# A change to a kernel

A Trainium2 kernel in Tile. Each change is traced through the code before it is run; then its result is given, and at the end why.

## The inputs

From the reference program:

~~~python
D_MODEL = 1024
BATCH = 1
SEQ = 256
DEPTH = 1
D_MIX = 512
N_BRANCH = 3
GLA_HEADS = 4
GLA_DK = 64
GLA_DV = 128
GLA_RANK = 16
GLA_TAU = 16.0
GLA_CHUNK = 64
POOL_WINDOWS = (2, 4, 8, 16)
POOL_GROUPS = 4
POOL_GC = D_MIX // POOL_GROUPS
MOBA_HEADS = 8
MOBA_DH = D_MIX // MOBA_HEADS
MOBA_BLOCK = 256
MOBA_TOPK = 3
MOBA_QBLOCK = 128
D_FF = -(-8 * D_MODEL // (3 * 256)) * 256
EPS = 1e-6
NEG = -1e30
IN_SIZES = (GLA_HEADS * GLA_DK, GLA_HEADS * GLA_DK, GLA_HEADS * GLA_DV, GLA_RANK,
            GLA_HEADS * GLA_DV, D_MIX, D_MIX, D_MIX, D_MIX, N_BRANCH * D_MODEL)
D_IN = sum(IN_SIZES)
D_FF_2 = 2816
HEAD_DIM = 64
NSA_HEADS = 8
NSA_KV_GROUPS = 2
NSA_HPG = NSA_HEADS // NSA_KV_GROUPS
CMP_BLOCK = 32
CMP_STRIDE = 16
CMP_HIDDEN = 256
SEL_BLOCK = 64
SEL_TOP_N = 16
SEL_Q_BLOCK = 64
WINDOW = 512
WIN_Q_BLOCK = 128
FOX_HEADS = 8
FOX_Q_BLOCK = 128
MEM_LEN = 256
MEM_HEADS = 4
MEM_HEAD_DIM = D_MODEL // MEM_HEADS
NUM_BUCKETS = 32
MAX_DISTANCE = 128
RMS_EPS = 1e-6
def setup_inputs(seed=0):
    out = dict(first_inputs(seed))
    for name, value in second_inputs(seed + 1).items():
        if name != "x":
            out[name + "_2"] = value
    return out
def setup_inputs(seed=0):
    import zlib
    import numpy as np
    out = dict(_drawn_inputs(seed))
    spreads = {}
    factors = {'gla_b_g': 2.933,
     'ffn1_norm_2': 8.0,
     'mix_norm_2': 8.0,
     'cmp_pos_k_2': 8.0,
     'cmp_pos_v_2': 3.42,
     'mem_q_norm_2': 8.0,
     'mem_kv_norm_2': 8.0,
     'ffn2_norm_2': 23.991,
     'final_norm_2': 8.378}
    for name, (base, spread) in spreads.items():
        noise = np.random.default_rng([zlib.crc32(name.encode()), seed]).standard_normal(out[name].shape)
        drawn = base * np.exp(spread * noise) if base else spread * noise
        out[name] = __import__('jax').numpy.asarray(drawn.astype(out[name].dtype))
    for name, factor in factors.items():
        out[name] = (out[name] * factor).astype(out[name].dtype)
    return out
~~~

## The kernel

This version passes the check below. Parts that the changes do not touch are left out, as marked.

~~~python
from contextlib import ExitStack
import numpy as np
import concourse.bacc as bacc
import concourse.bass as bass
import concourse.tile as tile
from concourse import mybir
from concourse.bass_utils import run_bass_kernel_spmd
F32 = mybir.dt.float32
F32R = mybir.dt.float32r
U32 = mybir.dt.uint32
AF = mybir.ActivationFunctionType
OP = mybir.AluOpType
AX = mybir.AxisListType
PSUM = bass.MemoryType.PSUM
T = 256
D = 1024
KD = D // 128
# ... lines 18 to 20 left out
WT = 2080
WB = 7
GLA_SLOTS = (128, 1, 2, 4, 8, 16, 32, 64, 129)
NCMP = 15
# ... lines 25 to 30 left out
def shape_constants():
# ... lines 32 to 62 left out
    cols = np.concatenate([np.arange(128), np.arange(256)])[None, :]
# ... lines 64 to 68 left out
    ohr = np.zeros((33, 384), f)
    dist = 255 - y
    ohr[t5_bucket(dist), y] = dist >= 0
    ohr[32] = np.where(dist < 0, NEG, 0)
    c["oh_tok"] = ohr
    xx = np.arange(512)
    dist = xx - 256
    ohb = np.zeros((33, 512), f)
    ohb[t5_bucket(dist), xx] = dist >= 0
    ohb[32] = np.where(dist < 0, NEG, 0)
    c["oh_cmp"] = ohb
    tt = (np.arange(2)[None, :, None] * 128 + p[:, None, None])
# ... lines 81 to 86 stand in the diff
    return c
def build(nc, tc, I, out, stop=None, taps=None):
    es = ExitStack()
    with es:
        _build(nc, tc, I, out, es, stop, taps or {})
def _build(nc, tc, I, out, es, stop, taps):
    P = lambda name, bufs=1, **kw: es.enter_context(tc.tile_pool(name=name, bufs=bufs, **kw))
    wp = P("w")
    cp = P("c")
    xp = P("x")
    hp = P("h")
    sm = P("s")
    pacc = P("pacc", space=PSUM)
    psc = P("psc", space=PSUM)
    dp = P("dram", space=bass.MemoryType.DRAM)
    mm = nc.tensor.matmul
    vec, act, pool = nc.vector, nc.scalar, nc.gpsimd
# ... lines 104 to 106 left out
    def dram2(x):
        return x[0] if len(x.shape) == 3 else x
    def bcast(x, n, off=0, parts=128):
        return bass.AP(tensor=x.tensor, offset=x.offset + off, ap=[[0, parts], [1, n]])
    ident = cp.tile([128, 128], F32, name="ident")
    half = cp.tile([128, 1], F32, name="half")
    one = cp.tile([128, 1], F32, name="one")
    vec.memset(half, -0.5)
# ... lines 115 to 132 stand in the diff
            m = na * b
            H = wp.tile([128, WT // 2], F32R, name="wh", tag="wh", bufs=WB)
            L = wp.tile([128, WT // 2], F32R, name="wl", tag="wl", bufs=WB)
            r = raw[:, a0 * b:a0 * b + m]
            views = [(H[:, :m], L[:, :m], r)]
            if pairs:
                hv, lv = [w[:, :m].rearrange("p (a j g d) -> p a j g d", a=na, j=4, g=2) for w in (H, L)]
                rv = r.rearrange("p (a g j d) -> p a g j d", a=na, g=2, j=4)
                views = [(hv[:, :, :, g], lv[:, :, :, g], rv[:, :, g]) for g in range(2)]
            for hv, lv, rv in views:
                act.activation(hv, rv, AF.Copy)
                vec.tensor_tensor(lv, rv, hv.bitcast(F32), op=OP.subtract)
            parts.append((a0, na, H[:, :m].rearrange("p (a b) -> p a b", a=na),
                          L[:, :m].rearrange("p (a b) -> p a b", a=na)))
        return parts
    def wsubs(w, c0, n, K=KD, pairs=False):
        w = dram2(w)
        ks = min(K, WT // n)
        if K % ks:
            ks = K // 2
        v = w.rearrange("(k p) n -> p k n", p=128)
        return [(k0 + a0, na, H, L) for k0 in range(0, K, ks)
                for a0, na, H, L in split(v[:, k0:k0 + ks, c0:c0 + n], ks, n, pairs)]
    def mm3(ps, lh, ll, rh, rl, first, last):
        mm(ps, lh, rh, start=first, stop=False)
        mm(ps, lh, rl, start=False, stop=False)
        mm(ps, ll, rh, start=False, stop=last)
    def acc(n=512):
        return pacc.tile([128, 512], F32, name="acc", tag="acc", bufs=4)
    def tok_half(subs, n, hT, t, off=0):
        ps = acc()
        hH, hL = hT
        tot = sum(s[1] for s in subs)
        ts = slice(t * 128, t * 128 + 128)
        for k0, ks, H, L in subs:
# ... lines 168 to 172 left out
    def tok(w, c0, n, hT, evac, K=KD, subs=None):
        subs = subs or wsubs(w, c0, n, K)
        for t in range(2):
            evac(t, tok_half(subs, n, hT, t))
        return subs
    def stat(subs, sel, hT):
        ps = acc()
        hH, hL = hT
        tot = sum(s[1] for s in subs)
        for k0, ks, H, L in subs:
            for k in range(ks):
                kk = k0 + k
                mm3(ps[:, :256], sel(H[:, k]), sel(L[:, k]), hH[:, kk, :], hL[:, kk, :], kk == 0, kk == tot - 1)
        return ps[:, :256]
    def cols(j):
        return lambda w: w[:, j * 128:j * 128 + 128]
# ... lines 189 to 192 left out
        pool.tensor_tensor(r2, r, half.to_broadcast([128, m]), op=OP.pow)
        return r2
    def hl_from(ps, H, L, scale=None):
        if scale is None:
            act.activation(H, ps, AF.Copy)
            vec.tensor_tensor(L, ps, H.bitcast(F32), op=OP.subtract)
        else:
            act.activation(H, ps, AF.Copy, scale=scale)
            vec.scalar_tensor_tensor(L, ps, scale, H.bitcast(F32), op0=OP.mult, op1=OP.subtract)
    def tp_bank():
        return psc.tile([128, 512], F32, name="tp", tag="tp", bufs=2)
    def transposed(src, t, H, L, k0=0, scale=None):
        n = src.shape[-1] // 128
        for g in range(0, n, 4):
            tp = tp_bank()
            for k in range(4):
                nc.tensor.transpose(tp[:, k * 128:k * 128 + 128], src[:, (g + k) * 128:(g + k + 1) * 128], ident)
            ts = slice(t * 128, t * 128 + 128)
            hl_from(tp.rearrange("p (k t) -> p k t", k=4), H[:, k0 + g:k0 + g + 4, ts], L[:, k0 + g:k0 + g + 4, ts],
                    scale)
    def hT_tiles(k=KD):
        return (hp.tile([128, k, T], F32R, name="hH", tag="h8", bufs=4),
                hp.tile([128, k, T], F32R, name="hL", tag="h8", bufs=4))
    def small_T(ap, n):
        return (ap.tile([128, 4, T], F32R, name="oH", tag="oT", bufs=n),
                ap.tile([128, 4, T], F32R, name="oL", tag="oT", bufs=n))
    def junk(shape, name):
        return sm.tile(shape, F32, name=name, tag="junk", bufs=3)
    def wide(name):
        return hp.tile([128, 2, D], F32, name=name, tag="h8", bufs=4)
    def norm_half(src, nw, t, hT):
        sq = junk([128, D], "sq")
        ss = sm.tile([128, 1], F32, name="ss", tag="ss", bufs=4)
        act.activation(sq, src, AF.Square, accum_out=ss)
        r = rstd_of(ss, D)
        y = junk([128, D], "y")
        vec.scalar_tensor_tensor(y, src, r, nw, op0=OP.mult, op1=OP.mult)
        transposed(y, t, hT[0], hT[1])
    def norm_hT(src, nw):
        hT = hT_tiles()
        for t in range(2):
            norm_half(src[:, t], nw, t, hT)
        return hT
    def post_norm(t, ps, nw):
        ss = sm.tile([128, 2], F32, name="ss2", tag="ss2", bufs=4)
        for c in range(2):
            jk = junk([128, 512], "jk")
            act.activation(jk, ps[c], AF.Square, accum_out=ss[:, c:c + 1])
        s1 = sm.tile([128, 1], F32, name="s1", tag="ss", bufs=4)
        vec.tensor_tensor(s1, ss[:, 0:1], ss[:, 1:2], op=OP.add)
        r = rstd_of(s1, D)
        y = junk([128, D], "py")
        for c in range(2):
            cs = slice(c * 512, c * 512 + 512)
            vec.scalar_tensor_tensor(y[:, cs], ps[c], r, nw[:, cs], op0=OP.mult, op1=OP.mult)
# ... lines 248 to 258 stand in the diff
                H = fp.tile([128, nk, T], F32R, name="pH%d" % c0)
                L = fp.tile([128, nk, T], F32R, name="pL%d" % c0)
                pT.append((H, L))
                sg = wsubs(wg, c0, n)
# ... lines 263 to 281 stand in the diff
            s0 = 0
            for gsz in groups:
                subs = [(2 * s + a0, na, H, L) for s in range(s0, s0 + gsz)
                        for a0, na, H, L in split(v[:, 2 * s:2 * s + 2, :], 2, D)]
                s0 += gsz
                for t in range(2):
                    ts = slice(t * 128, t * 128 + 128)
                    for c in range(2):
                        cs = slice(c * 512, c * 512 + 512)
                        for k0, ks, H, L in subs:
                            for k in range(ks):
                                kk = k0 + k
# ... lines 294 to 299 stand in the diff
        ps = [[None, None], [None, None]]
        subs = [wsubs(w, c * 512, 512) for c in range(2)]
        for c in range(2):
            for t in range(2):
                ps[t][c] = tok_half(subs[c], 512, hT, t)
        for t in range(2):
            post(t, ps[t])
    def add_half(scale):
        def post(t, ps):
            for c in range(2):
                cs = slice(c * 512, c * 512 + 512)
                vec.scalar_tensor_tensor(x[:, t, cs], ps[c], scale, x[:, t, cs], op0=OP.mult, op1=OP.add)
        return post
    def heads_attn(ap, q, k, v, bias, n=8):
        o = [acc(), acc()]
        sums = ap.tile([128, 2, 8], F32, name="sums", tag="sums", bufs=2)
        for h in range(n):
# ... lines 317 to 322 left out
            nm = ap.tile([128, 2], F32, name="nm", tag="nm", bufs=3)
# ... lines 324 to 327 left out
            tp = tp_bank()
# ... lines 329 to 340 left out
    def log_sigmoid(ap, z, n, tag):
        m = junk([128, 2, n], "lsm")
        vec.scalar_tensor_tensor(m, z, -1.0, z, op0=OP.mult, op1=OP.min)
        act.activation(m, m, AF.Exp)
        act.activation(m, m, AF.Ln, bias=one)
        vec.scalar_tensor_tensor(m, z, 0.0, m, op0=OP.min, op1=OP.subtract)
        return m
    def gated(ap, m, th, y, first):
        if first:
            vec.scalar_tensor_tensor(m, th, 1.0, y, op0=OP.add, op1=OP.mult)
        else:
            tmp = junk([128, 512], "gtmp")
            vec.scalar_tensor_tensor(tmp, th, 1.0, y, op0=OP.add, op1=OP.mult)
            pool.tensor_tensor(m, m, tmp, op=OP.add)
    def block1_mixer():
        hT = norm_hT(x, nw0)
        w_in = I["w_in"]
        with tc.tile_pool(name="b1", bufs=1) as ap, ExitStack() as gs:
            gp = gs.enter_context(tc.tile_pool(name="b1g", bufs=1))
            lev_f = wp.tile([128, WT], F32, name="levf", tag="raw", bufs=3)[:, :9 * 128]
            nc.gpsimd.dma_start(lev_f, I["levels"])
# ... lines 362 to 378 stand in the diff
            ps = stat(sub, cols(0), hT)
            vec.tensor_copy(g1[0:16], ps[0:16])
            z = junk([128, 2, 256], "z")
            for t in range(2):
                ps = psc.tile([128, 512], F32, name="lg", tag="tp", bufs=2)
                mm(ps[:, :256], g1[:, t * 128:t * 128 + 128], wg2, start=True, stop=True)
                act.activation(z[:, t], ps[:, :256], AF.Copy)
            g = log_sigmoid(gp, z, 256, "g")
            gH = gp.tile([128, 2, 256], F32R, name="gH")
            gL = gp.tile([128, 2, 256], F32R, name="gL")
            hl_from(g, gH, gL)
            gq = gp.tile([128, 2, T], F32, name="gq")
            gk = gp.tile([128, 2, T], F32, name="gk")
            sub = wsubs(w_in, 0, 512)
# ... lines 393 to 399 left out
            def ev(t, ps):
                act.activation(gv[:, t], ps, AF.Copy)
            tok(w_in, 512, 512, hT, ev)
            AT = gp.tile([128, 4, 3, 128], F32, name="AT")
            for j in range(2):
                f = wide("f").rearrange("p a (s t) -> p a s t", s=8)
                for t in range(2):
                    for c in range(2):
# ... lines 408 to 411 left out
                        act.activation(f[:, t, c * 4:c * 4 + 4].rearrange("p s t -> p (s t)"), ps, AF.Exp,
                                       scale=1.0 / 16.0)
# ... lines 414 to 419 left out
                for e in range(2):
                    h = 2 * j + e
                    rs = slice(e * 64, e * 64 + 64)
                    dg = psc.tile([128, 512], F32, name="dg", tag="sc", bufs=2)
                    for t in range(2):
                        ts = slice(t * 128, t * 128 + 128)
# ... lines 426 to 430 left out
                    for t in range(2):
                        lp = psc.tile([128, 512], F32, name="lp", tag="sc", bufs=2)
                        for i in range(7):
# ... lines 434 to 436 left out
                            mm(lp[:, i * 64:i * 64 + 64], kf[rs, t, sl], up, start=True, stop=True)
# ... lines 438 to 442 left out
            sr = gp.tile([128, 2, 512], F32, name="sr")
            def ev(t, ps):
                th = junk([128, 512], "th")
                act.activation(th, ps, AF.Tanh, scale=0.5)
                vec.scalar_tensor_tensor(sr[:, t], th, 1.0, ps, op0=OP.add, op1=OP.mult)
# ... lines 448 to 454 stand in the diff
                    hs = slice(h * 128, h * 128 + 128)
                    if t == 0:
                        mm(o[:, hs], AT[:, h, 0], gv[:, 0, hs], start=True, stop=True)
                    else:
                        mm(o[:, hs], AT[:, h, 2], gv[:, 0, hs], start=True, stop=False)
                        mm(o[:, hs], AT[:, h, 1], gv[:, 1, hs], start=False, stop=True)
                sq = junk([128, 4, 128], "osq")
                act.activation(sq.rearrange("p h d -> p (h d)"), o, AF.Square)
                ss = gp.tile([128, 4], F32, name="gss", tag="gss", bufs=2)
                vec.tensor_reduce(ss, sq, axis=AX.X, op=OP.add)
                r = rstd_of(ss, 128, 4)
                ya = junk([128, 512], "ya")
                for h in range(4):
                    hs = slice(h * 128, h * 128 + 128)
                    vec.scalar_tensor_tensor(ya[:, hs], o[:, hs], r[:, h:h + 1], sr[:, t, hs], op0=OP.mult,
# ... lines 470 to 477 stand in the diff
            nc.gpsimd.dma_start(band, I["band"].rearrange("p (g n) -> p g n", g=4))
            nc.gpsimd.dma_start(pw, I["pool_w"][0].rearrange("g c d -> c g d"))
            psl = bp.tile([128, 4], F32, name="psl")
            with nc.allow_non_contiguous_dma("small vector"):
                nc.gpsimd.dma_start(psl, I["pool_scale"][0].rearrange("(g p) -> p g", p=128))
            u = junk([128, 2, 512], "u")
# ... lines 484 to 490 stand in the diff
                mm(ps[:, 0:256], u[:, 0, cs], band[:, g, 0:256], start=True, stop=False)
                mm(ps[:, 128:256], u[:, 1, cs], band[:, g, 256:384], start=False, stop=True)
                pg = junk([128, 256], "pg")
                vec.tensor_copy(pg, ps[:, 0:256])
                ps2 = psc.tile([128, 512], F32, name="pl2", tag="tp", bufs=2)
                mm(ps2[:, 0:256], pw[:, g], pg, start=True, stop=True)
                hl_from(ps2[:, 0:256], ob[0][:, g], ob[1][:, g], psl[:, g:g + 1])
            mq = bp.tile([128, 4, T], F32, name="mq")
            mk = bp.tile([128, 4, T], F32, name="mk")
            sub = wsubs(w_in, 2064, 512)
# ... lines 501 to 503 left out
            sub = wsubs(w_in, 2576, 512)
            for j in range(4):
                ps = stat(sub, cols(j), hT)
                vec.tensor_copy(mk[:, j], ps)
            mv = bp.tile([128, 2, 512], F32, name="mv")
            def ev(t, ps):
                act.activation(mv[:, t], ps, AF.Copy)
            tok(w_in, 3088, 512, hT, ev)
            def bias(h, s, sc):
                vec.scalar_tensor_tensor(s, dist, -(2.0 ** -(h + 1)), sc[:, :384], op0=OP.mult, op1=OP.add)
            rs = lambda h: slice((h % 2) * 64, (h % 2) * 64 + 64)
            o, sums = heads_attn(bp, lambda h: mq[rs(h), h // 2], lambda h: mk[rs(h), h // 2],
# ... lines 516 to 522 stand in the diff
                                  rc[:, t, :, None].to_broadcast([128, 8, 64]), op=OP.mult)
# ... lines 524 to 552 stand in the diff
            nc.gpsimd.dma_start(tb[0:32], I["rel_bias_table_2"])
            oht = junk([33, 384], "oht")
            nc.gpsimd.dma_start(oht, I["oh_tok"])
            ohc = junk([33, 512], "ohc")
            nc.gpsimd.dma_start(ohc, I["oh_cmp"])
            dr = dp.tile([8, 128, 384], F32, name="dr")
            db = dp.tile([8, 512], F32, name="db")
            for oh, n in ((oht, 384), (ohc, 512)):
                ps = tp_bank()
                mm(ps[0:8, :n], tb, oh, start=True, stop=True)
                rr = junk([8, 512], "rr")
                vec.tensor_copy(rr[:, :n], ps[0:8, :n])
                if n == 384:
# ... lines 566 to 572 stand in the diff
            for h in range(8):
                nc.gpsimd.dma_start(bT[h * 15:h * 15 + 15],
                                    bass.AP(tensor=db.tensor, offset=db.offset + h * 512 + 1,
                                            ap=[[16, NCMP], [1, 256]]))
# ... lines 577 to 579 left out
            for t in range(2):
                ps = tp_bank()
                mm(ps[:, 0:120], bT[:, t * 128:t * 128 + 128], flip, start=True, stop=True)
                vec.tensor_copy(bcm[:, t], ps[:, 0:120])
            cmask = bp.tile([128, 2, NCMP], F32, name="cmask")
            nc.gpsimd.dma_start(cmask, I["cmp_mask"].rearrange("p (t c) -> p t c", t=2))
            chead = bp.tile([120, 8], F32, name="chead")
            nc.gpsimd.dma_start(chead, I["cmp_head"])
            crep = bp.tile([NCMP, 120], F32, name="crep")
# ... lines 589 to 595 stand in the diff
                ps = stat(sub, cols(j), hT)
                pv = ps.rearrange("p (t r) -> p r t", r=2)
                vec.tensor_copy(kv2[0:64, 0], pv[0:64, 0])
                act.activation(tmp[0:64, 1], pv[0:64, 1], AF.Copy)
                act.activation(tmp[64:128, 0], pv[64:128, 0], AF.Copy)
                vec.tensor_copy(kv2[64:128, 1], pv[64:128, 1])
                nc.gpsimd.dma_start(kv2[64:128, 0], tmp[0:64, 1])
                nc.gpsimd.dma_start(kv2[0:64, 1], tmp[64:128, 0])
# ... lines 604 to 615 stand in the diff
            sub = wsubs(w, 0, 512, pairs=True)
            for j in range(4):
                ps = stat(sub, cols(j), hT)
                act.activation(qn[:, j], ps, AF.Copy, scale=0.125)
            sub = wsubs(w, 896, 408)
            kw_ = bp.tile([128, T], F32, name="kw_")
            vec.tensor_copy(kw_, stat(sub, cols(1), hT))
            vsw = bp.tile([128, 2, 384], F32, name="vsw")
            gth = bp.tile([128, 2, 24], F32, name="gth")
            def ev(t, ps):
                act.activation(vsw[:, t], ps[:, 0:384], AF.Copy)
                act.activation(gth[:, t], ps[:, 384:408], AF.Tanh, scale=0.5)
# ... lines 628 to 649 stand in the diff
                vec.tensor_tensor(h3, hx, hx, op=OP.mult)
                vec.tensor_scalar(h3, h3, 0.044715, 1.0, op0=OP.mult, op1=OP.add)
                vec.tensor_tensor(h3, h3, hx, op=OP.mult)
                act.activation(h3, h3, AF.Tanh, scale=float(np.sqrt(2.0 / np.pi)))
                vec.tensor_scalar(hx, hx, 0.5, None, op0=OP.mult)
                vec.scalar_tensor_tensor(hid.rearrange("p m g c -> p m (g c)"), h3, 1.0, hx, op0=OP.add, op1=OP.mult)
                ps = tp_bank()
                for g in range(2):
                    for m in range(2):
                        if nm == "k":
                            mm(ps[g * 64:g * 64 + 64, 0:NCMP], w2[:, m], hid[:, m, g], start=m == 0, stop=m == 1)
# ... lines 661 to 675 left out
            on = bp.tile([128, 2, 512], F32, name="on")
            h8 = lambda a: a.rearrange("p (h d) -> p h d", h=8)
            def combine(i, t, o, sums, first):
# ... lines 679 to 686 left out
                else:
                    tmp = junk([128, 512], "ctmp")
                    vec.tensor_tensor(h8(tmp), h8(o), fb, op=OP.mult)
                    pool.tensor_tensor(on[:, t], on[:, t], tmp, op=OP.add)
            for t in range(2):
                ts = slice(t * 128, t * 128 + 128)
# ... lines 693 to 709 left out
                tp = tp_bank()
# ... lines 711 to 717 left out
            def bias(h, s, sc):
                vec.tensor_tensor(s[:, 0:128], sc[:, 0:128], Tz[:, h, 128:256], op=OP.add)
                vec.tensor_tensor(s[:, 128:384], sc[:, 128:384], Tz[:, h], op=OP.add)
            for i, (kk, v0) in enumerate(((ks_, 0), (kw_, 256))):
                o, sums = heads_attn(bp, lambda h: qn[grow(h), h % 4], lambda h: kk[grow(h)],
                                     lambda s, h: vsw[:, s, v0 + (h // 4) * 64:v0 + (h // 4) * 64 + 64], bias)
                for t in range(2):
                    combine(1 + i, t, o[t], sums[:, t], False)
            oa = small_T(ap, 4)
# ... lines 727 to 732 stand in the diff
            nc.gpsimd.dma_start(tri, I["tri"])
            causal = bp.tile([128, 128], F32, name="causal")
            nc.gpsimd.dma_start(causal, I["causal"])
            bfg = bp.tile([128, 8], F32, name="bfg")
            nc.gpsimd.dma_start(bfg, bcast(I["mix_b_forget_2"], 8))
            qf = bp.tile([128, 4, T], F32, name="qf")
            kf = bp.tile([128, 4, T], F32, name="kf2")
            vf = bp.tile([128, 2, 512], F32, name="vf")
            fz = bp.tile([128, 2, 8], F32, name="fz")
            sub = wsubs(w, 2328 + 260, 260)
            def ev(t, ps):
                act.activation(vf[:, t, 260:512], ps[:, 0:252], AF.Copy)
                vec.tensor_tensor(fz[:, t], ps[:, 252:260], bfg, op=OP.add)
# ... lines 746 to 766 left out
            def ev(t, ps):
                act.activation(vf[:, t, 0:260], ps[:, 0:260], AF.Copy)
            tok(w, 2328, 260, hT, ev)
            sub = wsubs(w, 1304, 512)
            for j in range(4):
                act.activation(qf[:, j], stat(sub, cols(j), hT), AF.Copy, scale=0.125)
            sub = wsubs(w, 1816, 512)
            for j in range(4):
                vec.tensor_copy(kf[:, j], stat(sub, cols(j), hT))
            def bias(h, s, sc):
                vec.scalar_tensor_tensor(s[:, 0:128], sc[:, 0:128], ct[:, 0, h:h + 1], fb[:, h, 0:128], op0=OP.add,
                                         op1=OP.add)
                vec.scalar_tensor_tensor(s[:, 128:384], sc[:, 128:384], ct[:, 1, h:h + 1], fb[:, h, 128:384],
                                         op0=OP.add, op1=OP.add)
            rs = lambda h: slice((h % 2) * 64, (h % 2) * 64 + 64)
            o, sums = heads_attn(bp, lambda h: qf[rs(h), h // 2], lambda h: kf[rs(h), h // 2],
# ... lines 783 to 785 left out
            ob = small_T(ap, 4)
            for t in range(2):
                ym = junk([128, 512], "ym")
# ... lines 789 to 802 stand in the diff
                    def ev(t, ps):
                        gated(bp, mixed[:, t, c * 512:c * 512 + 512], ths[b, c][:, t], ps, b == 0)
                    tok(I[wn], c * 512, 512, oT, ev, K=4)
            mT = hT_tiles()
# ... lines 807 to 827 stand in the diff
                sub = wsubs(I["mem_w_q_2"], c * 512, 512)
                for j in range(4):
                    act.activation(qT[:, c * 4 + j], stat(sub, cols(j), hT), AF.Copy, scale=1.0 / 16.0)
            oT = hT_tiles()
            for h in range(4):
                sc = psc.tile([128, 512], F32, name="msc", tag="sc", bufs=2)
                sums = ap.tile([128, 2], F32, name="msum", tag="msum", bufs=2)
                nm = ap.tile([128, 2], F32, name="mnm", tag="mnm", bufs=2)
                p = ap.tile([128, 2, 256], F32, name="mp", tag="mp", bufs=2)
                for t in range(2):
                    ts = slice(t * 128, t * 128 + 128)
# ... lines 839 to 847 left out
                tp = tp_bank()
# ... lines 849 to 862 left out
    def final():
        nw = norm_w(I["final_norm_2"])
        for t in range(2):
            sq = junk([128, D], "sq")
            ss = sm.tile([128, 1], F32, name="ss", tag="ss", bufs=4)
            act.activation(sq, x[:, t], AF.Square, accum_out=ss)
            r = rstd_of(ss, D)
            y = junk([128, D], "y")
            vec.scalar_tensor_tensor(y, x[:, t], r, nw, op0=OP.mult, op1=OP.mult)
            nc.sync.dma_start(out[0, t * 128:t * 128 + 128], y)
    def dump():
        nc.sync.dma_start(out[0].rearrange("(h p) d -> p h d", p=128), x)
    block1_mixer()
    if stop == "mix1":
# ... lines 877 to 886 stand in the diff
    if stop == "mix2":
        return dump()
# ... lines 889 to 895 stand in the diff
    "w_branch_b", "w_branch_c", "w_out", "norm_mix_post", "norm_ffn_pre", "ffn_w_gate", "ffn_w_up", "ffn_w_down",
    "norm_ffn_post", "mem_2", "rel_bias_table_2", "ffn1_norm_2", "ffn1_w_gate_2", "ffn1_w_up_2", "ffn1_w_down_2",
    "mix_norm_2", "mix_w_in_2", "mix_b_forget_2", "cmp_pos_k_2", "cmp_pos_v_2", "cmp_k_w1_2", "cmp_k_w2_2",
    "cmp_v_w1_2", "cmp_v_w2_2", "w_up_nsa_2", "w_up_fox_2", "mix_w_out_2", "mem_q_norm_2", "mem_kv_norm_2",
    "mem_w_q_2", "mem_w_kv_2", "mem_w_o_2", "ffn2_norm_2", "ffn2_w_gate_2", "ffn2_w_up_2", "ffn2_w_down_2",
    "final_norm_2",
]
def kernel(**inputs):
    nc = bacc.Bacc("TRN2", target_bir_lowering=False, num_devices=1)
    arrays = {n: np.ascontiguousarray(inputs[n]) for n in _INS}
    arrays.update(shape_constants())
    I = {n: nc.dram_tensor("in_" + n, a.shape, mybir.dt.from_np(a.dtype), kind="ExternalInput").ap()
# ... lines 908 to 913 left out
~~~

## The check

Each version is built for the chip and then run in the instruction-level simulator with its race detector on. The run must end, and the outputs must be finite and agree with the reference within bounds. A version can fail by a data race, a semaphore race, a deadlock, NaN or inf, wrong values, a read of memory that it has not written, or a refusal by the build. The simulator fills memory that was never written with NaN and refuses most reads of bytes that still belong to an earlier tile. Tile gives a tile its slot at its first write; tiles of one tag take their slots in the order in which the code first writes them, while other ready work may be reordered; a deadlock over slots is found when the kernel is built. The race detector takes semaphore waits and drains, with what follows from them, as order. Queue order serves between TensorE's matmuls and transposes, except in the row-tile case below; on another engine it does not order a compute instruction's write after an earlier compute instruction's read, whatever the distance. It also counts as data races, when nothing orders them, two engines on one PSUM bank and 32-partition quadrant, reads included; two matmuls from different row tiles of one tiling mode into one bank and quadrant; and two Pool instructions in which different Q7 cores both read or both write the same 16 partitions, the cores being counted from each operand's start partition. A wait on an engine's compute instruction covers its earlier compute instructions. Most reads of SBUF or PSUM bytes last written under another tensor's name are refused, padding included.

## Change 1, to the kernel above

~~~diff
--- before.py
+++ after.py
@@ -81,6 +81,8 @@
     c["cmp_mask"] = (tt >= np.arange(NCMP)[None, None, :] * 16 + 31).astype(f).reshape(128, 2 * NCMP)
     hc = np.arange(8 * NCMP)
     c["cmp_head"] = (hc[:, None] // NCMP == np.arange(8)[None, :]).astype(f)
+    blk = np.arange(128)
+    c["cmp_sum"] = ((blk[:, None] % 32 == np.arange(32)[None, :]) & (blk[:, None] % 32 < 30)).astype(f)
     c["cmp_flip"] = ((hc[:, None] // NCMP == hc[None, :] // NCMP)
                      & (hc[:, None] % NCMP == NCMP - 1 - hc[None, :] % NCMP)).astype(f)
     c["cmp_rep"] = (np.arange(NCMP)[:, None] == hc[None, :] % NCMP).astype(f)
@@ -115,18 +117,24 @@
     vec.memset(one, 1.0)
     x = xp.tile([128, 2, D], F32, name="x")
     xin = I["x"][0].rearrange("(h p) d -> p h d", p=128)
-    nc.scalar.dma_start(x[:, 0], xin[:, 0])
-    nc.gpsimd.dma_start(x[:, 1], xin[:, 1])
-    def norm_w(src):
+    for t in range(2):
+        nc.sync.dma_start(x[:, t], xin[:, t])
+    def norm_w(src, eng=nc.gpsimd):
         t = sm.tile([128, D], F32, name="nw", tag="nw", bufs=2)
-        nc.gpsimd.dma_start(t, bcast(src, D))
+        eng.dma_start(t, bcast(src, D))
         return t
-    nw0 = norm_w(I["norm_mix_pre"])
-    nc.gpsimd.dma_start(ident, I["ident"])
+    nw0 = norm_w(I["norm_mix_pre"], nc.scalar)
+    nc.scalar.dma_start(ident, I["ident"])
     def split(src, a, b, pairs=False):
         n = a * b
         raw = wp.tile([128, WT], F32, name="raw", tag="raw", bufs=3)
-        nc.sync.dma_start(raw[:, :n].rearrange("p (a b) -> p a b", a=a), src)
+        rv = raw[:, :n].rearrange("p (a b) -> p a b", a=a)
+        if isinstance(src, list):
+            w = b // len(src)
+            for i, one_src in enumerate(src):
+                nc.sync.dma_start(rv[:, :, i * w:i * w + w], one_src)
+        else:
+            nc.sync.dma_start(rv, src)
         parts = []
         na = a if n <= WT // 2 else a // 2
         for a0 in range(0, a, na):
@@ -248,11 +256,17 @@
         for c in range(2):
             cs = slice(c * 512, c * 512 + 512)
             vec.tensor_tensor(x[:, t, cs], x[:, t, cs], y[:, cs], op=OP.add)
-    def ffn(src, nw, wg, wu, wd, post, then):
+    def ffn(src, nw, wg, wu, wd, post, fill=None):
         hT = norm_hT(src, nw)
         KF = FF // 128
         with tc.tile_pool(name="ffn", bufs=1) as fp:
+            if fill:
+                fill(fp)
             pT = []
+            late = []
+            def flush():
+                while late:
+                    late.pop(0)()
             for c0 in range(0, FF, 512):
                 n = min(512, FF - c0)
                 nk = n // 128
@@ -263,19 +277,22 @@
                 gs = []
                 for t in range(2):
                     ps = tok_half(sg, n, hT, t)
+                    flush()
                     g = fp.tile([128, 512], F32, name="g", tag="g", bufs=4)
                     act.activation(g[:, :n], ps[:, :n], AF.Silu)
                     gs.append(g)
                 su = wsubs(wu, c0, n)
                 for t in range(2):
                     ps = tok_half(su, n, hT, t)
-                    g = gs[t]
-                    vec.tensor_tensor(g[:, :n], g[:, :n], ps[:, :n], op=OP.mult)
-                    tp = tp_bank()
-                    for k in range(nk):
-                        nc.tensor.transpose(tp[:, k * 128:k * 128 + 128], g[:, k * 128:k * 128 + 128], ident)
-                    ts = slice(t * 128, t * 128 + 128)
-                    hl_from(tp[:, :n].rearrange("p (k t) -> p k t", k=nk), H[:, :, ts], L[:, :, ts])
+                    flush()
+                    vec.tensor_tensor(gs[t][:, :n], gs[t][:, :n], ps[:, :n], op=OP.mult)
+                    def tail(g=gs[t], t=t, n=n, nk=nk, H=H, L=L):
+                        tp = tp_bank()
+                        for k in range(nk):
+                            nc.tensor.transpose(tp[:, k * 128:k * 128 + 128], g[:, k * 128:k * 128 + 128], ident)
+                        ts = slice(t * 128, t * 128 + 128)
+                        hl_from(tp[:, :n].rearrange("p (k t) -> p k t", k=nk), H[:, :, ts], L[:, :, ts])
+                    late.append(tail)
             v = dram2(wd).rearrange("(k p) n -> p k n", p=128)
             accs = [[acc(), acc()] for t in range(2)]
             groups = [1] * 7 + [2, 2]
@@ -294,6 +311,7 @@
                                 pH, pL = pT[kk // 4]
                                 mm3(accs[t][c], pH[:, kk % 4, ts], pL[:, kk % 4, ts], H[:, k, cs], L[:, k, cs],
                                     kk == 0, kk == KF - 1)
+                    flush()
             for t in range(2):
                 post(t, accs[t])
     def out_proj(w, hT, post):
@@ -362,17 +380,15 @@
             lev = gp.tile([128, 9 * 128], F32R, name="lev")
             lmask = gp.tile([128, 7, 64], F32, name="lmask")
             nc.gpsimd.dma_start(lmask, I["level_mask"].rearrange("p (l n) -> p l n", l=7))
-            wg2 = ap.tile([33, 256], F32, name="wg2")
+            wg2 = gp.tile([33, 256], F32, name="wg2")
             vec.memset(wg2, 0.0)
             nc.gpsimd.dma_start(wg2[0:16], I["gla_w_g2"][0])
             nc.gpsimd.dma_start(wg2[32:33], I["gla_b_g"])
-            g1 = ap.tile([33, T], F32, name="g1")
+            g1 = gp.tile([33, T], F32, name="g1")
             vec.memset(g1, 0.0)
             vec.memset(g1[32:33], 1.0)
-            gnw = ap.tile([128, 128], F32, name="gnw")
+            gnw = gp.tile([128, 128], F32, name="gnw")
             nc.gpsimd.dma_start(gnw, bcast(I["gla_norm"], 128))
-            dist = ap.tile([128, 384], F32, name="dist")
-            nc.gpsimd.dma_start(dist, I["dist"])
             act.activation(lev, lev_f, AF.Copy)
             pool.tensor_scalar(gnw, gnw, 0.5, None, op0=OP.mult)
             sub = wsubs(w_in, 1024, 128)
@@ -448,7 +464,7 @@
                 srv = sr[:, t].rearrange("p (h d) -> p h d", h=4)
                 pool.tensor_tensor(srv, srv, gnw[:, None, :].to_broadcast([128, 4, 128]), op=OP.mult)
             tok(w_in, 1040, 512, hT, ev)
-            oa = small_T(ap, 6)
+            oa = small_T(ap, 2)
             for t in range(2):
                 o = acc()
                 for h in range(4):
@@ -470,8 +486,19 @@
                                              op1=OP.mult)
                 transposed(ya, t, oa[0], oa[1])
                 tap("gla%d" % t, ya)
+            ths = {}
+            def gates(bs, c):
+                for b in bs:
+                    th = ap.tile([128, 2, 512], F32, name="gth%d%d" % (b, c), tag="gth", bufs=4)
+                    ths[b, c] = th
+                    def ev(t, ps):
+                        act.activation(th[:, t], ps, AF.Tanh, scale=0.5)
+                    tok(w_in, 3600 + b * D + c * 512, 512, hT, ev)
+            gates([1, 0, 2], 0)
             gs.close()
             bp = gs.enter_context(tc.tile_pool(name="b1m", bufs=1))
+            dist = bp.tile([128, 384], F32, name="dist")
+            nc.gpsimd.dma_start(dist, I["dist"])
             braw = wp.tile([128, WT], F32, name="band", tag="raw", bufs=3)
             band = braw[:, :1536].rearrange("p (g n) -> p g n", g=4)
             pw = braw[:, 1536:2048].rearrange("p (g n) -> p g n", g=4)
@@ -484,7 +511,7 @@
             def ev(t, ps):
                 act.activation(u[:, t], ps, AF.Copy)
             tok(w_in, 1552, 512, hT, ev)
-            ob = small_T(ap, 6)
+            ob = small_T(bp, 4)
             for g in range(4):
                 cs = slice(g * 128, g * 128 + 128)
                 ps = psc.tile([128, 512], F32, name="pl", tag="tp", bufs=2)
@@ -516,7 +543,7 @@
                                  lambda s, h: mv[:, s, h * 64:h * 64 + 64], bias)
             rc = bp.tile([128, 2, 8], F32, name="rc")
             vec.reciprocal(rc, sums)
-            oc = small_T(ap, 6)
+            oc = small_T(bp, 4)
             for t in range(2):
                 ym = junk([128, 512], "ym")
                 vec.tensor_tensor(ym.rearrange("p (h d) -> p h d", h=8), o[t].rearrange("p (h d) -> p h d", h=8),
@@ -524,29 +551,26 @@
                 transposed(ym, t, oc[0], oc[1])
                 tap("moba%d" % t, ym)
             mixed = wide("mixed")
+            gates([0, 1, 2], 1)
             for c in range(2):
-                ths = {}
-                for b in range(3):
-                    th = bp.tile([128, 2, 512], F32, name="gth%d%d" % (b, c), tag="gth", bufs=4)
-                    ths[b] = th
+                for b, wn, oT in ((1, "w_branch_b", ob), (0, "w_branch_a", oa), (2, "w_branch_c", oc)):
+                    th = ths[b, c]
                     def ev(t, ps):
-                        act.activation(th[:, t], ps, AF.Tanh, scale=0.5)
-                    tok(w_in, 3600 + b * D + c * 512, 512, hT, ev)
-                for b, (wn, oT) in enumerate((("w_branch_b", ob), ("w_branch_a", oa), ("w_branch_c", oc))):
-                    gi = (1, 0, 2)[b]
-                    def ev(t, ps):
-                        gated(bp, mixed[:, t, c * 512:c * 512 + 512], ths[gi][:, t], ps, b == 0)
+                        gated(bp, mixed[:, t, c * 512:c * 512 + 512], th[:, t], ps, b == 1)
                     tok(I[wn], c * 512, 512, oT, ev, K=4)
             mT = hT_tiles()
             for t in range(2):
                 transposed(mixed[:, t], t, mT[0], mT[1], scale=0.5)
                 tap("mixed%d" % t, mixed[:, t])
+            mem_norm()
             nw = norm_w(I["norm_mix_post"])
             out_proj(I["w_out"], mT, lambda t, ps: post_norm(t, ps, nw))
     def block2_mixer():
         hT = norm_hT(x, norm_w(I["mix_norm_2"]))
         w = I["mix_w_in_2"]
         with tc.tile_pool(name="b2", bufs=1) as ap, ExitStack() as gs:
+            with tc.tile_pool(name="b2v", bufs=1) as vp:
+                mem_v(vp)
             bp = gs.enter_context(tc.tile_pool(name="b2n", bufs=1))
             tb = bp.tile([33, 8], F32, name="tb")
             vec.memset(tb, 1.0)
@@ -566,7 +590,7 @@
                     nc.gpsimd.dma_start(dr, rr[:, None, :n].to_broadcast([8, 128, n]))
                 else:
                     nc.gpsimd.dma_start(db, rr)
-            Tz = bp.tile([128, 8, 256], F32, name="Tz")
+            Tz = wide("Tz").rearrange("p a (b n) -> p (a b) n", n=256)
             nc.gpsimd.dma_start(Tz, bass.AP(tensor=dr.tensor, offset=dr.offset + 127,
                                             ap=[[383, 128], [128 * 384, 8], [1, 256]]))
             bT = junk([120, 256], "bT")
@@ -589,7 +613,9 @@
             nc.gpsimd.dma_start(crep, I["cmp_rep"])
             kvs = {}
             sub = wsubs(w, 512, 384)
-            xq = {}
+            X = hp.tile([128, 16, 128], F32R, name="X", tag="h8", bufs=4)
+            act.activation(X.rearrange("p i (a n) -> p i a n", n=32)[:, :, :, 30:32],
+                           ident[:, 0:1, None, None].to_broadcast([128, 16, 4, 2]), AF.Copy, scale=0.0)
             for j, nm in enumerate(("k", "v")):
                 kv2 = bp.tile([128, 2, 128], F32, name="kv2" + nm)
                 tmp = junk([128, 2, 128], "kvt" + nm)
@@ -604,12 +630,15 @@
                 pos = bp.tile([128, 16], F32, name="pos" + nm)
                 with nc.allow_non_contiguous_dma("small table"):
                     nc.gpsimd.dma_start(pos, I["cmp_pos_%s_2" % nm][0].rearrange("(i r) d -> (r d) i", r=2))
-                xk = bp.tile([128, 16, 2, NCMP], F32, name="xk" + nm)
+                xk = bp.tile([128, 16, 2, NCMP], F32, name="xk", tag="xk", bufs=1)
                 for g in range(2):
                     src = bass.AP(tensor=kv2.tensor, offset=kv2[:, g].offset,
                                   ap=[list(kv2.ap[0]), [1, 16], [8, NCMP]])
                     vec.tensor_tensor(xk[:, :, g], src, pos[:, :, None].to_broadcast([128, 16, NCMP]), op=OP.add)
-                xq[nm] = xk
+                e0 = 64 if nm == "v" else 0
+                xkf = xk.rearrange("p i g c -> p i (g c)")
+                act.activation(X[:, :, e0:e0 + 30], xkf, AF.Copy)
+                vec.tensor_tensor(X[:, :, e0 + 32:e0 + 62], xkf, X[:, :, e0:e0 + 30].bitcast(F32), op=OP.subtract)
             ks_ = bp.tile([128, T], F32, name="ks_")
             vec.tensor_copy(ks_, stat(sub, cols(2), hT))
             qn = bp.tile([128, 4, T], F32, name="qn")
@@ -628,22 +657,27 @@
             tok(w, 896, 408, hT, ev, subs=sub)
             kc = bp.tile([128, NCMP], F32, name="kc")
             vc = bp.tile([NCMP, 128], F32, name="vc")
-            for nm in ("k", "v"):
+            sel = bp.tile([128, 32], F32, name="sel")
+            nc.gpsimd.dma_start(sel, I["cmp_sum"])
+            w1 = [dram2(I["cmp_%s_w1_2" % nm]).rearrange("(i p) n -> p i n", p=128) for nm in ("k", "v")]
+            hps = acc()
+            for i0 in range(0, 16, 4):
+                for k0, ks, H, L in split([w[:, i0:i0 + 4] for w in w1], 4, 512):
+                    for k in range(ks):
+                        i = i0 + k0 + k
+                        mm(hps, X[:, i], H[:, k], start=i == 0, stop=False)
+                        mm(hps, X[:, i], L[:, k], start=False, stop=i == 15)
+            hsb = junk([128, 512], "hsb")
+            act.activation(hsb, hps, AF.Copy)
+            for n, nm in enumerate(("k", "v")):
                 hid = bp.tile([128, 2, 2, NCMP], F32, name="hid", tag="hid", bufs=2)
-                w1 = dram2(I["cmp_%s_w1_2" % nm]).rearrange("(i p) n -> p i n", p=128)
-                raws = []
-                for i0 in (0, 8):
-                    raw = wp.tile([128, WT], F32, name="raw1", tag="raw", bufs=3)
-                    rv = raw[:, :2048].rearrange("p (a b) -> p a b", a=8)
-                    nc.sync.dma_start(rv, w1[:, i0:i0 + 8])
-                    raws.append(rv)
                 w2 = bp.tile([128, 2, 64], F32, name="w2", tag="w2", bufs=2)
                 nc.gpsimd.dma_start(w2, dram2(I["cmp_%s_w2_2" % nm]).rearrange("(k p) n -> p k n", p=128))
                 ps = tp_bank()
+                rs = slice(n * 64, n * 64 + 64)
                 for m in range(2):
-                    for i in range(16):
-                        mm(ps[:, m * 32:m * 32 + 30], raws[i // 8][:, i % 8, m * 128:m * 128 + 128],
-                           xq[nm][:, i].rearrange("p g c -> p (g c)"), start=i == 0, stop=i == 15)
+                    c0 = n * 256 + m * 128
+                    mm(ps[:, m * 32:m * 32 + 32], hsb[rs, c0:c0 + 128], sel[rs], start=True, stop=True)
                 hx = bp.tile([128, 2, 30], F32, name="hx", tag="hx", bufs=2)
                 vec.tensor_copy(hx, ps[:, 0:64].rearrange("p (m n) -> p m n", m=2)[:, :, 0:30])
                 h3 = bp.tile([128, 2, 30], F32, name="h3", tag="hx3", bufs=2)
@@ -727,6 +761,14 @@
             for t in range(2):
                 transposed(on[:, t], t, oa[0], oa[1])
                 tap("nsa%d" % t, on[:, t])
+            ths = {}
+            for b in range(2):
+                for c in range(2):
+                    th = ap.tile([128, 2, 512], F32, name="g2th%d%d" % (b, c), tag="gth", bufs=4)
+                    ths[b, c] = th
+                    def ev(t, ps):
+                        act.activation(th[:, t], ps, AF.Tanh, scale=0.5)
+                    tok(w, 2848 + b * D + c * 512, 512, hT, ev)
             gs.close()
             bp = gs.enter_context(tc.tile_pool(name="b2f", bufs=1))
             tri = bp.tile([128, 256], F32, name="tri")
@@ -789,14 +831,6 @@
                 vec.tensor_tensor(h8(ym), h8(o[t]), rc[:, t, :, None].to_broadcast([128, 8, 64]), op=OP.mult)
                 transposed(ym, t, ob[0], ob[1])
                 tap("fox%d" % t, ym)
-            ths = {}
-            for b in range(2):
-                for c in range(2):
-                    th = bp.tile([128, 2, 512], F32, name="g2th%d%d" % (b, c), tag="gth", bufs=4)
-                    ths[b, c] = th
-                    def ev(t, ps):
-                        act.activation(th[:, t], ps, AF.Tanh, scale=0.5)
-                    tok(w, 2848 + b * D + c * 512, 512, hT, ev)
             mixed = wide("mixed")
             for b, (wn, oT) in enumerate((("w_up_nsa_2", oa), ("w_up_fox_2", ob))):
                 for c in range(2):
@@ -807,21 +841,37 @@
             for t in range(2):
                 transposed(mixed[:, t], t, mT[0], mT[1], scale=0.5)
             out_proj(I["mix_w_out_2"], mT, add_half(1.0))
+    mkv = dp.tile([128, 2, 8, T], F32, name="mkv")
+    mnT = []
+    def mem_norm():
+        nw = norm_w(I["mem_kv_norm_2"])
+        mnT.extend(hT_tiles())
+        for t in range(2):
+            mt = junk([128, D], "memx")
+            nc.gpsimd.dma_start(mt, I["mem_2"][0, t * 128:t * 128 + 128])
+            norm_half(mt, nw, t, mnT)
+    def mem_k(c):
+        def fill(fp):
+            for u in range(2):
+                sub = wsubs(I["mem_w_kv_2"], c * 512 + u * 256, 256)
+                for j in range(2):
+                    sp = fp.tile([128, T], F32, name="sp", tag="sp", bufs=2)
+                    act.activation(sp, stat(sub, cols(j), mnT), AF.Copy)
+                    nc.gpsimd.dma_start(mkv[:, 0, c * 4 + u * 2 + j], sp)
+        return fill
+    def mem_v(fp):
+        for u in range(4):
+            def ev(t, ps):
+                sp = fp.tile([128, T], F32, name="sp", tag="sp", bufs=2)
+                act.activation(sp, ps[:, :T], AF.Copy)
+                nc.gpsimd.dma_start(mkv[:, 1, t * 4 + u], sp)
+            tok(I["mem_w_kv_2"], D + u * 256, 256, mnT, ev)
     def mem_attn():
         with tc.tile_pool(name="mem", bufs=1) as ap:
-            mt = ap.tile([128, 2, D], F32, name="memx")
-            nc.gpsimd.dma_start(mt, I["mem_2"][0].rearrange("(h p) d -> p h d", p=128))
-            mnT = norm_hT(mt, norm_w(I["mem_kv_norm_2"]))
-            kT = ap.tile([128, 8, T], F32, name="mkT")
-            for c in range(2):
-                sub = wsubs(I["mem_w_kv_2"], c * 512, 512)
-                for j in range(4):
-                    act.activation(kT[:, c * 4 + j], stat(sub, cols(j), mnT), AF.Copy)
-            v = ap.tile([128, 2, D], F32, name="mv2")
-            for c in range(2):
-                def ev(t, ps):
-                    act.activation(v[:, t, c * 512:c * 512 + 512], ps, AF.Copy)
-                tok(I["mem_w_kv_2"], D + c * 512, 512, mnT, ev)
+            kv = ap.tile([128, 2, 8, T], F32, name="mkvs")
+            nc.gpsimd.dma_start(kv, mkv)
+            kT = kv[:, 0]
+            v = kv[:, 1].rearrange("p (t k) d -> p t (k d)", t=2)
             hT = norm_hT(x, norm_w(I["mem_q_norm_2"]))
             qT = ap.tile([128, 8, T], F32, name="mqT")
             for c in range(2):
@@ -877,10 +927,10 @@
         return dump()
     nwp = norm_w(I["norm_ffn_post"])
     ffn(x, norm_w(I["norm_ffn_pre"]), I["ffn_w_gate"], I["ffn_w_up"], I["ffn_w_down"],
-        lambda t, ps: post_norm(t, ps, nwp), None)
+        lambda t, ps: post_norm(t, ps, nwp), mem_k(0))
     if stop == "ffn":
         return dump()
-    ffn(x, norm_w(I["ffn1_norm_2"]), I["ffn1_w_gate_2"], I["ffn1_w_up_2"], I["ffn1_w_down_2"], add_half(0.5), None)
+    ffn(x, norm_w(I["ffn1_norm_2"]), I["ffn1_w_gate_2"], I["ffn1_w_up_2"], I["ffn1_w_down_2"], add_half(0.5), mem_k(1))
     if stop == "ffn1":
         return dump()
     block2_mixer()
@@ -889,7 +939,7 @@
     mem_attn()
     if stop == "mem":
         return dump()
-    ffn(x, norm_w(I["ffn2_norm_2"]), I["ffn2_w_gate_2"], I["ffn2_w_up_2"], I["ffn2_w_down_2"], add_half(0.5), None)
+    ffn(x, norm_w(I["ffn2_norm_2"]), I["ffn2_w_gate_2"], I["ffn2_w_up_2"], I["ffn2_w_down_2"], add_half(0.5))
     final()
 _INS = [
     "x", "norm_mix_pre", "w_in", "gla_w_g2", "gla_b_g", "gla_norm", "pool_w", "pool_scale", "w_branch_a",
~~~

### Trace

1. The hunks in order.
 - Constants: a new table `cmp_sum`, [128,32].
 - Setup: `x` loads move to sync, `norm_w` gains `eng`, and `split` accepts a list of sources (tag `raw`).
 - `ffn`: a `fill` hook, plus deferred transposes through `late`/`flush` (tags `tp`, `g`; tiles pH/pL).
 - Block 1: `wg2`, `g1`, `gnw` go to `gp`, `dist` goes to `bp`, and `oa`, `ob`, `oc` are split over pools.
 - Block 1 gates: they come from `ap`, tag `gth`, bufs=4, in two calls of `gates`. `mem_norm()` is added (tags `h8`, `junk`, `nw`).
 - Block 2: `mem_v` added, `Tz` and `X` in tag `h8`, the compression MLP rewritten (`acc`, `junk`, `sel`), gate tiles moved to `ap`.
 - Memory attention: K and V pass through the DRAM tile `mkv`. Two `ffn` calls get `mem_k`.

2. `split` with a list. `w = b // len(src)` = 512//2 = 256. Pieces i=0 and i=1 fill rv columns 0:256 and 256:512 for a=4, so 2048 of 2080 columns are written. na: n=2048 exceeds 1040, so na=2, m=1024, and every byte read as `r` was written. The pieces are disjoint, so their completion order does not matter. Closed.

3. `ffn` deferral. Does a down-projection matmul read pT before its tail is traced? Each tail is flushed after the next `tok_half`. The last tail (c0=2560, n=256, t=1) is left until the `flush()` in the down-projection loop, whose first group is s=0 and reads kk 0 and 1, that is pT[0]. kk 20 and 21 come in the last group, well after that flush. Default arguments bind g, t, n, nk, H, L. `g` has four slots and at most a few are pending. Closed.

4. Tag `h8`, four slots. In block 1, `hT` holds 2, then `mixed` 1, then `mT` 2. `hT` is last read by the gates. `mnT` takes 2 beside `mT` once `mixed` is transposed: 4. Each `ffn` has `hT` 2 + `mnT` 2 = 4. In block 2, `hT` 2 + `mnT` 2; after `mem_v` the latter frees, then `Tz` 1 and `X` 1 make 4. `Tz` is 8·256·4 = 8192 bytes, equal to `wide`. The printed uses fit.

5. Compression MLP. Is any column of `X` unwritten? For k: 0:30 and 32:62; for v: 64:94 and 96:126; the Copy with scale 0.0 writes 30:32 of each 32-block from finite `ident`. All 128 are covered. `hps` rows 0:64 hold k (H then L halves), 64:128 hold v. `sel[rs]` adds rows r and r+32, and c0 = n·256 + m·128 selects that tensor's columns. Start is true only at i=0 on the H matmul, stop at i=15 on L. `hsb` and `sel[rs]` share start partition 0 or 64. Closed.

6. `mkv`. K blocks c·4+u·2+j run 0..7 over c, u, j. V blocks t·4+u run 0..7, and `p (t k) d -> p t (k d)` restores 1024 columns per t. All 16 are written under the name `mkv` before `kv` is loaded. Closed.

7. Tag `gth` in block 1. `gates([1, 0, 2], 0)` first writes (1,0), (0,0), (2,0): three of the four slots. Their only readers are `gated(bp, mixed[...], th[:, t], ps, b == 1)` in the final `for c` loop at c=0. Before that loop the code calls `gates([0, 1, 2], 1)`. (0,1) takes slot four. (1,1) needs a fifth. Which release can supply it?

8. The earliest release is that of (1,0), after its c=0 `gated` calls for t=0 and t=1. Can those run ahead of the blocked writes, since ready work may be reordered? They need `ps`, from `tok(I[wn], 0, 512, oT, ev, K=4)`, and that calls `acc()`, tag `acc`, bufs=4.

9. The `acc` tiles in code order from the second `gates` call:
 - (0,1) t=0 and t=1: evacuated into slot four and freed.
 - (1,1) t=0 and t=1: their Tanh writes `th` of (1,1), which has no slot, so both accumulators stay held.
 - (2,1) t=0 and t=1: its tile is behind (1,1) in the tag, so both stay held.
 That makes 4 of 4 `acc` slots. The next `acc` first write is w_branch_b, c=0, t=0. It needs a fifth slot, or a release that only those Tanh instructions give.

10. The circle: Tanh (1,1) waits for a `gth` slot; that waits for `gated` on (1,0); that waits for a branch matmul; that waits for an `acc` slot; that waits for Tanh (1,1) or (2,1). Reordering does not break it, since first writes within tag `acc` keep code order. Does another `gth` tile free earlier? (0,0) and (2,0) are read by the later w_branch_a and w_branch_c passes, so no; (0,1) is read at c=1. The earlier form held only three tiles per c, with their readers following at once, so four slots were enough there.

11. Block 2 with the same tag: b in 0..1 and c in 0..1 give four tiles for four slots, each read later. That one closes.

12. Space. In block 1, 24 KiB of `oT` in `ap` become 8 KiB plus 16 KiB of `gth`; in `b1m`, 16 KiB of gates become 16 KiB of `ob`/`oc`. That is about level. Block 2 carries 16 KiB more during `b2n`, less 8 KiB for `Tz` and some for `xk`; the total cannot be formed, as tiles in left-out lines count too.

13. Weighing. The slot circle of steps 7 to 10 follows from printed lines alone and holds on every schedule: six live gate tiles against four slots, with the four accumulators used up before any reader can issue. It should be met while the kernel is being built, before any value exists. A space refusal in block 2 is only a remote possibility. The forecast is a deadlock over slots.

Verdict before the run: it deadlocks (chance of passing: 3 in 100).

### Result

The version deadlocked.

~~~text
DeadlockException: Deadlock detected!
Tile nw_2296 (needed by I-2297, InstDMACopy from kernel.py::124) is waiting for a slot of tag 'nw' (without tag= or offset=, a tile's tag is its name) of pool 's' (bufs=2); all of that tag's slots are held by nw_2066, nw_2120.
Tile gth11_1646 (needed by I-1692, InstActivation from kernel.py::495) is waiting for a slot of tag 'gth' of pool 'b1' (bufs=4); all of that tag's slots are held by gth00_804, gth01_1573, gth10_731, gth20_877.
Tile acc_1802 (needed by I-1803, InstMatmult from kernel.py::165) is waiting for a slot of tag 'acc' (without tag= or offset=, a tile's tag is its name) of pool 'pacc' (bufs=4); all of that tag's slots are held by acc_1667, acc_1693, acc_1740, acc_1766.
Tile wh_1920 (needed by I-1922, InstActivation from kernel.py::151) is waiting for a slot of tag 'wh' (without tag= or offset=, a tile's tag is its name) of pool 'w' (bufs=7); all of that tag's slots are held by wh_1794, wh_1798, wh_1832, wh_1836, wh_1874, wh_1878, wh_1916.
Tile raw_2122 (needed by I-2123, InstDMACopy from kernel.py::137) is waiting for a slot of tag 'raw' (without tag= or offset=, a tile's tag is its name) of pool 'w' (bufs=3); all of that tag's slots are held by raw_1914, raw_1952, raw_1994.
If the tiles on a line above must be live at the same time, raise bufs= for their tag or give some of them another tag.
  line 960, in kernel: with tile.TileContext(nc) as tc:
~~~

## Trying a fix

Steps 7 to 10 found this fault. `gth11_1646` waits in pool `b1` (bufs=4), held by `gth10_731`, `gth00_804`, `gth20_877` and `gth01_1573`; `acc_1802` waits behind four held accumulators, `acc_1667` to `acc_1766`. The second `gates` call must follow the c=0 readers.

~~~diff
--- before.py
+++ after.py
@@ -552,6 +552,7 @@
                 tap("moba%d" % t, ym)
             mixed = wide("mixed")
-            gates([0, 1, 2], 1)
             for c in range(2):
+                if c == 1:
+                    gates([0, 1, 2], 1)
                 for b, wn, oT in ((1, "w_branch_b", ob), (0, "w_branch_a", oa), (2, "w_branch_c", oc)):
                     th = ths[b, c]
~~~

The c=0 branch matmuls and `gated` calls now come before the tiles of c=1, so their accumulators need no later gate, and they release three `gth` slots for (1,1) and (2,1). `hT` stays live up to the c=1 gates, but `hT`, `mixed` and the first of `mT` fit the four `h8` slots. No space is added. A space refusal in block 2, where 16 KiB of gates now stand beside `b2n`, or a fault in the rewritten compression, could still have been hidden. Chance of passing: 83 in 100.

The patched version passed the check.

The run confirms that placing the c=1 gates after the c=0 readers cures the circle, and that neither the feared space refusal nor a fault in the rewritten compression stops this check; the patched version was not run on a chip. That order is one cure, not the only one: five `gth` slots would also break the circle, for 4 KiB more in `ap`, which no run tried. The patch gives up tracing the c=1 gates ahead of the c=0 branches. The hoist of the c=0 gates above `gs.close()` stays. The other hunks passed together, and no run tested one alone.

## Why change 1 failed

The rule that decides is in the statement of the check above: tiles of one tag are first written in code order, so the branch's accumulators cannot overtake those of the gates. Before the change, each c wrote three gate tiles and then traced their readers, so four slots were enough and the accumulators of a gate never waited for a reader behind them.

On a chip. The build stops while the instructions are being ordered, so no program exists and nothing reaches a chip.

The trace in hindsight. The forecast was right, and steps 7 to 10 decided it. The message prints `acc` tiles without saying whose they are; their numbers, on both sides of I-1692 and below `acc_1802`, fit gates (1,1) and (2,1). The first result settles that the circle exists. The pass of the patched version settles step 12 as far as the build goes: the pools fit. Step 4 is wrong in giving each `ffn` the two `mnT` tiles: their last reader is `mem_v` in block 2, so the third `ffn` does not hold them. The count there is lower, and the verdict does not depend on it. The `nw`, `raw` and `wh` waits were not forecast; with no `bufs` raised they were gone in the patched version, which fits work backed up behind the circle.

To carry over. When a change hoists producers of a rotating tag ahead of their readers, count the tiles live before the first reader against `bufs`. Then check whether the blocked producers also hold every slot of any other tag, such as a PSUM tag, that the reader needs.
